# A change to a kernel

A Trainium2 kernel in Tile for eight cores. Each change is traced through the code before it is run; then its result is given, and at the end why.

## The inputs

From the reference program:

~~~python
D_MODEL = 1024
BATCH = 1
SEQ = 1024
DEPTH = 2
N_A_LAYERS = DEPTH // 2
N_B_LAYERS = DEPTH - N_A_LAYERS
MEM_TOKENS = 256
MEM_HEADS = 4
MEM_HEAD_DIM = 64
MEM_WIDTH = MEM_HEADS * MEM_HEAD_DIM
CONV_CH = D_MODEL - MEM_WIDTH
CONV_WIDTH = 31
MIX_WIDTH_A = CONV_CH + MEM_WIDTH
SB_HEADS = 4
SB_HEAD_DIM = 128
SB_WIDTH = SB_HEADS * SB_HEAD_DIM
MIX_WIDTH_B = SB_WIDTH + MEM_WIDTH
Q_BLOCK = 128
N_GROUPS = 4
EXPERTS_PER_GROUP = 4
EXPERT_TOP_K = 2
EXPERT_HIDDEN = D_MODEL // 8
EPS = 1e-6
kernel_name = "yoco_conformer_stickbreak_hmoe"
~~~

The reference program's inputs, by name, type and shape, before any split over the cores:

~~~text
x: bfloat16 [1, 1024, 1024]
mem: bfloat16 [1, 256, 1024]
mem_norm_g: bfloat16 [1024]
mix_norm_g: bfloat16 [2, 1024]
ffn_norm_g: bfloat16 [2, 1024]
w_in_a: bfloat16 [1, 1024, 1792]
conv_w: bfloat16 [1, 31, 768]
conv_ln_g: bfloat16 [1, 768]
conv_ln_b: bfloat16 [1, 768]
w_out_a: bfloat16 [1, 1024, 1024]
w_in_b: bfloat16 [1, 1024, 768]
sb_q_norm_g: bfloat16 [1, 128]
w_out_b: bfloat16 [1, 768, 1024]
kv_norm_g: bfloat16 [1024]
w_kv: bfloat16 [1024, 1024]
sb_k_norm_g: bfloat16 [128]
w_mem_kv: bfloat16 [2, 1024, 512]
mem_q_norm_g: bfloat16 [2, 64]
mem_k_norm_g: bfloat16 [2, 64]
router_g_w: bfloat16 [2, 1024, 4]
router_g_b: bfloat16 [2, 4]
router_e_w: bfloat16 [2, 4, 1024, 4]
router_e_b: bfloat16 [2, 4, 4]
moe_w_in: bfloat16 [2, 4, 4, 1024, 256]
moe_w_down: bfloat16 [2, 4, 4, 128, 1024]
~~~

## The kernel

This version passes the check below.

~~~python
import numpy as np
import ml_dtypes
from concourse import mybir
import concourse.bass as bass
BF = mybir.dt.bfloat16
F32 = mybir.dt.float32
ACT = mybir.ActivationFunctionType
OP = mybir.AluOpType
AX = mybir.AxisListType
G8 = [list(range(8))]
ALL8 = ("core_a", "core_b", "hbm")
EPS = 1e-6
CAP = 32
def input_shard_spec():
    return {
        "x": (None, ALL8, None),
        "conv_w": (None, None, ALL8),
        "moe_w_in": (None, ("core_a", "core_b"), "hbm", None, None),
        "moe_w_down": (None, ("core_a", "core_b"), "hbm", None, None),
    }
def _consts():
    a = np.arange
    t = a(128)
    c = {}
    c["ident"] = np.eye(128)
    c["tl"] = (t[:, None] < t[None, :]).astype(float)
    c["us"] = (t[:, None] > t[None, :]).astype(float)
    c["ones"] = np.ones((128, 128))
    c["sel"] = (t[:, None] // 4 == a(32)[None, :]).astype(float)
    c["pm"] = (t[:, None] % 4 == a(4)[None, :]).astype(float)
    c["cm"] = (t[:, None] % 32 == a(32)[None, :]).astype(float)
    E = np.zeros((128, 4, 36))
    for s in range(4):
        for j in range(31):
            E[j, s, 30 - j + s] = 0.5
    c["E"] = E.reshape(128, 144)
    c["ioc"] = np.broadcast_to(a(32) - 128.0, (128, 32))
    c["dm0"] = (t[:, None] < a(64)[None, :]).astype(float)
    c["dm1"] = (t[:, None] < 64 + a(64)[None, :]).astype(float)
    off, parts, o = {}, [], 0
    for k, v in c.items():
        off[k] = (o, v.shape[1])
        o += v.shape[1]
        parts.append(v)
    return np.concatenate(parts, 1).astype(ml_dtypes.bfloat16), off
def kernel(tc, ins, outs):
    nc = tc.nc
    carr, coff = _consts()
    cdram = nc.inline_tensor(carr, name="kconsts")
    ids = (nc.sync.partition_id(), nc.gpsimd.partition_id())
    most = _model(tc, ins, outs, carr, coff, cdram, ids, 1)
    with tc.If(most > CAP):
        _model(tc, ins, outs, carr, coff, cdram, ids, 128 // CAP)
def _model(tc, ins, outs, carr, coff, cdram, ids, rounds):
    nc = tc.nc
    V, S, T, P, SP = nc.vector, nc.scalar, nc.tensor, nc.gpsimd, nc.sync
    pid, ppid = ids
    with tc.sbuf_pool(name="w", bufs=1) as wp, tc.sbuf_pool(name="a", bufs=1) as ap, \
            tc.sbuf_pool(name="tmp", bufs=2) as tp, tc.psum_pool(name="ps", bufs=4) as pp:
        def bank(dt=F32, shape=None):
            return pp.tile([128, 512] if dt == F32 else [128, 1024], dt, name="bk", tag="bk")
        def acc():
            return pp.tile([128, 512], F32, name="acc", tag="acc")
        def warm(n, lhs=None):
            b = bank()
            lhs = C("ident") if lhs is None else lhs
            for _ in range(n):
                T.matmul(b[0:lhs.shape[1], :], lhsT=lhs, rhs=cst[:, 0:512], start=True, stop=True)
        def small(shape, dt=F32, name="sm", bufs=2, tag=None):
            return tp.tile(shape, dt, name=name, tag=tag or name, bufs=bufs)
        xs = ap.tile([128, 1024], BF, name="xs")
        SP.dma_start(out=xs[:], in_=ins["x"][0])
        cst = wp.tile([128, carr.shape[1]], BF, name="cst")
        SP.dma_start(out=cst[:], in_=cdram[:, :])
        def C(k):
            o, n = coff[k]
            return cst[:, o:o + n]
        memt = ap.tile([128, 2, 1024], BF, name="memt", tag="t4a")
        P.dma_start(out=memt[:], in_=ins["mem"][0].rearrange("(b p) d -> p b d", p=128))
        wa = wp.tile([128, 8, 2, 96], BF, name="wa")
        win = ins["w_in_a"][0].rearrange("(k p) n -> p k n", p=128)
        P.dma_start(out=wa[:, :, 0, :], in_=win[:, :, bass.ds(ppid * 96, 96)])
        P.dma_start(out=wa[:, :, 1, :], in_=win[:, :, bass.ds(ppid * 96 + 768, 96)])
        gr = wp.tile([64, 128], BF, name="gr")
        grow = {"mix0": (0, 8), "mix1": (8, 8), "ffn0": (16, 8), "ffn1": (24, 8), "kv": (32, 8), "memn": (40, 8),
                "clg": (48, 6), "clb": (54, 6), "sbq": (60, 1), "sbk": (61, 1)}
        for n_, (r0, src) in enumerate(((0, ins["mix_norm_g"].rearrange("l (k p) -> (l k) p", p=128)), (40, ins["mem_norm_g"].rearrange("(k p) -> k p", p=128)),
                        (16, ins["ffn_norm_g"].rearrange("l (k p) -> (l k) p", p=128)), (32, ins["kv_norm_g"].rearrange("(k p) -> k p", p=128)),
                        (48, ins["conv_ln_g"][0].rearrange("(k p) -> k p", p=128)), (54, ins["conv_ln_b"][0].rearrange("(k p) -> k p", p=128)),
                        (60, ins["sb_q_norm_g"][0:1, :]), (61, ins["sb_k_norm_g"].rearrange("(k p) -> k p", p=128)))):
            (SP if n_ < 4 else S).dma_start(out=gr[r0:r0 + src.shape[0], :], in_=src)
        eps1 = wp.tile([128, 8], F32, name="mhalf")
        V.memset(eps1[:], -0.5)
        wsm0 = small([128, 8], name="wsm0")
        S.activation(wsm0[:], eps1[:], ACT.Square)
        wb = wp.tile([31, 96], BF, name="wb")
        SP.dma_start(out=wb[:], in_=ins["conv_w"][0])
        wmk = wp.tile([128, 8, 2, 64], BF, name="wmk")
        lsel, hsel = pid // 4, pid % 4
        wmkv = ins["w_mem_kv"].rearrange("l (k p) n -> p (l k) n", p=128)
        for kv in range(2):
            SP.dma_start(out=wmk[:, :, kv, :], in_=wmkv[:, bass.ds(lsel * 8, 8), bass.ds(hsel * 64 + 256 * kv, 64)])
        mg = wp.tile([128, 2, 64], BF, name="mg")
        for i, nm in enumerate(("mem_q_norm_g", "mem_k_norm_g")):
            SP.dma_start(out=mg[:, i, :], in_=ins[nm][bass.ds(lsel, 1), :].to_broadcast([128, 64]))
        wq0 = wp.tile([128, 8, 256], BF, name="wq0", tag="wq")
        SP.dma_start(out=wq0[:], in_=win[:, :, 1536:1792])
        rb = wp.tile([128, 2, 20], BF, name="rb")
        rw = wp.tile([128, 2, 8, 20], BF, name="rw")
        gfr = [wp.tile([128, 1024], BF, name="gfr0", tag="gfr")]
        woa = wp.tile([128, 8, 1024], BF, name="woa", tag="wo")
        wi0 = wp.tile([128, 2, 8, 256], BF, name="wi0")
        wd0 = wp.tile([128, 2, 1024], BF, name="wd0")
        wkv = wp.tile([128, 8, 1024], BF, name="wkv")
        wib = wp.tile([128, 8, 768], BF, name="wib")
        wi, wd = [wi0], [wd0]
        def gated(src, *parts):
            for dst, in_ in parts:
                c_ = dst
                while len(c_.shape) > 2:
                    c_ = c_[:, 0]
                P.tensor_copy(c_[0:1, 0:1], src)
            for dst, in_ in parts:
                SP.dma_start(out=dst, in_=in_)
        def moe_parts(l):
            return [(wi[l][:, e], ins["moe_w_in"][l, 0, e].rearrange("(k p) n -> p k n", p=128)) for e in range(2)] + \
                [(wd[l][:], ins["moe_w_down"][l, 0].rearrange("e p n -> p e n"))]
        def row_parts(w, src, step):
            v = src.rearrange("(k p) n -> p k n", p=128)
            return [(w[:, k:k + step], v[:, k:k + step]) for k in range(0, v.shape[1], step)]
        def collective(out, in_, **kw):
            red = "reduce" in kw
            with tc.collective(replica_groups=G8, shared_outs=[out], shared_ins=[in_] if red else [], sems=1) as cc:
                inc = cc.remote_dma_broadcast_einops(out, in_, remote_sem=cc.sems[0], **kw)
                cc.wait_inc(cc.sems[0], inc, acquire=[out], acquire_for_writing=[in_] if red else [])
        def rsqrt(out, ss, n, width=1):
            t = small([128, width], name="rsq%d" % width)
            V.tensor_scalar(t[:], ss, 1.0 / n, EPS, OP.mult, OP.add)
            P.tensor_tensor(out, t[:], eps1[:, 0:width], OP.pow)
        def row_rstd(x_ap, n):
            junk = small([128, 1024], BF, name="junk", bufs=1)
            ss = small([128, 1], name="ss")
            S.activation(junk[:, 0:n], x_ap, ACT.Square, accum_out=ss[:])
            r_ = small([128, 1], name="rstd")
            rsqrt(r_[:], ss[:], n)
            return r_
        def transpose8(dst, src, gain=None, n=8, eng=None):
            b = bank(BF)
            for k in range(n):
                T.transpose(b[:, 128 * k:128 * k + 128], src[:, 128 * k:128 * k + 128], C("ident"))
            bv = b[:, 0:128 * n].rearrange("p (k t) -> p k t", k=n)
            if gain is None:
                h = n // 2
                V.tensor_copy(dst[:, 0:h], bv[:, 0:h])
                (V.tensor_copy if eng is V else S.copy)(dst[:, h:n], bv[:, h:n])
            else:
                V.tensor_tensor(dst[:], bv, gain.unsqueeze(2).to_broadcast([128, n, 128]), OP.mult)
        front = tc.manual_schedule(engines={mybir.EngineType.PE, mybir.EngineType.Activation, mybir.EngineType.DVE, mybir.EngineType.Pool})
        front.__enter__()
        identf = wp.tile([128, 128], F32, name="identf")
        V.tensor_copy(identf[:], C("ident"))
        def split(src, hi, lo, eng=V):
            S.copy(hi, src)
            eng.tensor_tensor(lo, src, hi, OP.subtract)
        gT = wp.tile([128, 64], F32, name="gT")
        def gain(nm):
            o, n = grow[nm]
            return gT[:, o:o + n]
        hTx = ap.tile([128, 1026], BF, name="hT0")
        hTl = ap.tile([128, 8, 128], BF, name="hTl", tag="da0")
        hTh = hTx[:, 0:1024].rearrange("p (k t) -> p k t", k=8)
        hb_ = bank(BF)
        for k in range(8):
            T.transpose(hb_[:, 128 * k:128 * k + 128], xs[:, 128 * k:128 * k + 128], C("ident"))
        hv = hb_[:].rearrange("p (k t) -> p k t", k=8)
        rx = row_rstd(xs[:], 1024)
        P.tensor_copy(hTx[:, 1024:1025], rx[:])
        P.tensor_tensor(hTx[:, 1025:1026], rx[:], hTx[:, 1024:1025], OP.subtract)
        mT = small([128, 2, 8, 128], BF, name="mT", bufs=1, tag="moexT")
        mms = small([128, 2], name="mms")
        def mem_tr(b):
            b_ = bank(BF)
            for k in range(8):
                T.transpose(b_[:, 128 * k:128 * k + 128], memt[:, b, 128 * k:128 * k + 128], C("ident"))
            for i in range(2):
                (S.copy if b else V.tensor_copy)(mT[:, b, 4 * i:4 * i + 4], b_[:, 512 * i:512 * i + 512].rearrange("p (k t) -> p k t", k=4))
        def mem_sq(b):
            junk = small([128, 1024], BF, name="junk", bufs=1)
            S.activation(junk[:], memt[:, b], ACT.Square, accum_out=mms[:, b:b + 1])
        gb = bank(BF)
        T.transpose(gb[:, 0:62], gr[0:62, :], C("ident")[0:62, 0:62])
        V.tensor_copy(gT[:, 0:62], gb[:, 0:62])
        V.tensor_tensor(hTh[:, 0:4], hv[:, 0:4], gain("mix0")[:, 0:4].unsqueeze(2).to_broadcast([128, 4, 128]), OP.mult)
        for k in range(4, 8):
            S.activation(hTh[:, k], hv[:, k], ACT.Copy, scale=gain("mix0")[:, k:k + 1])
        mem_tr(0)
        mem_sq(0)
        hall = ap.tile([128, 8, 1026], BF, name="hall", tag="big16")
        hl2 = [hall[:, :, 0:512], hall[:, :, 512:1026]]
        with tc.collective(replica_groups=G8, shared_outs=hl2, sems=2) as cc:
            incs = [cc.remote_dma_broadcast_einops(hl2[i], hTx[:, 512 * i:512 + 514 * i], remote_sem=cc.sems[i], repeat="R p f -> S p R f") for i in range(2)]
            for i in range(2):
                cc.wait_inc(cc.sems[i], incs[i], acquire=[hl2[i]])
        mem_tr(1)
        tw = wp.tile([128, 3, 36, 32], BF, name="tw", tag="w8")
        eb = bank()
        wr = small([128, 3, 36], BF, name="wr")
        Ev = C("E").rearrange("p (s j) -> p s j", s=4)
        for g in range(3):
            for s in range(4):
                T.matmul(eb[32 * s:32 * s + 32, 36 * g:36 * g + 36], lhsT=wb[:, 32 * g:32 * g + 32], rhs=Ev[0:31, s, :], start=True, stop=True)
        V.tensor_copy(wr[:], eb[:, 0:108].rearrange("p (g j) -> p g j", g=3))
        def twg(g, eng):
            eng.tensor_tensor(tw[:, g], C("cm").unsqueeze(1).to_broadcast([128, 36, 32]),
                              wr[:, g].unsqueeze(2).to_broadcast([128, 36, 32]), OP.mult)
        twg(0, V)
        twg(2, P)
        warm(5)
        wmh = wp.tile([128, 2, 8, 128], BF, name="wmh", tag="rc0")
        wmv = wmk[:].rearrange("p k a n -> p k (a n)")
        g_ = gain("memn")
        for k in range(8):
            S.activation(wmh[:, 0, k], wmv[:, k], ACT.Copy, scale=g_[:, k:k + 1])
            V.scalar_tensor_tensor(wmh[:, 1, k], wmv[:, k], g_[:, k:k + 1], wmh[:, 0, k], OP.mult, OP.subtract)
        mb = bank()
        for k in range(8):
            for j in range(2):
                for b in range(2):
                    T.matmul(mb[:, 128 * b:128 * b + 128], lhsT=mT[:, b, k, :], rhs=wmh[:, j, k],
                             start=(k + j + b == 0), stop=(k == 7 and j == 1), skip_group_check=True)
        mem_sq(1)
        twg(1, V)
        rm = small([128, 2], name="rm")
        rsqrt(rm[:], mms[:], 1024, 2)
        for k in range(8):
            V.scalar_tensor_tensor(hTl[:, k], hv[:, k], gain("mix0")[:, k:k + 1], hTh[:, k], OP.mult, OP.subtract)
        wag = wa[:].rearrange("p k a n -> p k (a n)")
        pbs = [acc() for _ in range(4)]
        def uproj(s, half):
            pb = pbs[s // 2]
            for k in range(4 * half, 4 * half + 4):
                T.matmul(pb[:, 192 * (s % 2):192 * (s % 2) + 192], lhsT=hall[:, s, 128 * k:128 * k + 128], rhs=wag[:, k, :],
                         start=(k == 0 and s % 2 == 0), stop=(k == 7), skip_group_check=True)
        for s in range(8):
            uproj(s, 0)
        def mem_attn(l, qb, rtok, dst, dlo=None):
            qv = qb.rearrange("p (h d) -> p h d", h=4)
            qs = small([128, 2, 4, 2, 64], BF, name="mqs", bufs=1)
            S.copy(qs[:, 0], qv.unsqueeze(2).to_broadcast([128, 4, 2, 64]))
            V.tensor_tensor(qs[:, 1], qv.unsqueeze(2).to_broadcast([128, 4, 2, 64]), qs[:, 0], OP.subtract)
            sq = small([128, 64], BF, name="msq", bufs=1)
            ss = small([128, 4], name="mqss")
            for h in range(4):
                S.activation(sq[:], qb[:, 64 * h:64 * h + 64], ACT.Square, scale=rtok, accum_out=ss[:, h:h + 1])
            rq = small([128, 4], name="mqr")
            rsqrt(rq[:], ss[:], 64, 4)
            yield
            tb = bank(BF)
            for j in range(2):
                for h in range(4):
                    T.transpose(tb[:, 512 * j + 128 * h:512 * j + 128 * h + 128], qs[:, j, h].rearrange("p a d -> p (a d)"), C("ident"))
            qT = small([128, 2, 4, 128], BF, name="mqT", bufs=1)
            V.tensor_copy(qT[:, 0], tb[:, 0:512].rearrange("p (a t) -> p a t", a=4))
            S.copy(qT[:, 1], tb[:, 512:1024].rearrange("p (a t) -> p a t", a=4))
            V.tensor_scalar(rq[:], rq[:], rtok, None, OP.mult)
            yield
            sb = [bank(), bank()]
            mx = small([128, 4], name="mmx")
            for h in range(4):
                for i in range(2):
                    T.matmul(sb[h // 2][:, 256 * (h % 2):256 * (h % 2) + 256], lhsT=qT[:, i, h, :], rhs=mall[:, 4 * l + h, 0:256],
                             start=(i == 0), stop=(i == 1))
            pe = small([128, 4, 256], BF, name="mpe", bufs=1)
            sm = small([128, 4], name="msum")
            nb = small([128, 4], name="mnb")
            for pr in range(2):
                V.tensor_reduce(mx[:, 2 * pr:2 * pr + 2], sb[pr][:].rearrange("p (h m) -> p h m", h=2), AX.X, OP.max)
                V.scalar_tensor_tensor(nb[:, 2 * pr:2 * pr + 2], mx[:, 2 * pr:2 * pr + 2], -1.0, rq[:, 2 * pr:2 * pr + 2], OP.mult, OP.mult)
                for h in (2 * pr, 2 * pr + 1):
                    S.activation(pe[:, h], sb[pr][:, 256 * (h % 2):256 * (h % 2) + 256], ACT.Exp,
                                 bias=nb[:, h:h + 1], scale=rq[:, h:h + 1], accum_out=sm[:, h:h + 1])
            yield
            rs = small([128, 4], name="mrec")
            V.reciprocal(rs[:], sm[:])
            pn = small([128, 4, 256], BF, name="mpn", bufs=1)
            for h in range(4):
                V.tensor_scalar(pn[:, h], pe[:, h], rs[:, h:h + 1], None, OP.mult)
            yield
            pT = small([128, 8, 128], BF, name="mpT", bufs=1)
            transpose8(pT, pn[:].rearrange("p h m -> p (h m)"), eng=V if l else S)
            yield
            ob = bank()
            for h in range(4):
                sl = slice(64 * (h % 2), 64 * (h % 2) + 64)
                todo = [(b, j) for b in range(2) for j in range(2 - l)]
                for i, (b, j) in enumerate(todo):
                    o = 256 + 128 * b + 64 * j
                    T.matmul(ob[sl, 128 * (h // 2):128 * (h // 2) + 128], lhsT=mall[:, 4 * l + h, o:o + 64], rhs=pT[:, 2 * h + b, :],
                             start=(i == 0), stop=(i == len(todo) - 1))
            ov = ob[:, 0:256].rearrange("p (a t) -> p a t", a=2)
            if dlo is None:
                V.tensor_copy(dst, ov)
            else:
                split(ov, dst, dlo)
            yield
        mixA = ap.tile([128, 10, 128], BF, name="mixA")
        up = ap.tile([128, 3, 264], BF, name="up")
        P.memset(up[:, :, 0:8], 0.0)
        rall = small([128, 8], name="rall")
        V.tensor_tensor(rall[:].unsqueeze(2), hall[:, :, 1024:1025], hall[:, :, 1025:1026], OP.add)
        rh = small([128, 8], name="rhalf")
        V.tensor_scalar(rh[:], rall[:], 0.5, None, OP.mult)
        pmr = small([128, 8, 4], name="pmr", bufs=1)
        V.tensor_tensor(pmr[:], C("pm").unsqueeze(1).to_broadcast([128, 8, 4]), rall[:].unsqueeze(2).to_broadcast([128, 8, 4]), OP.mult)
        mss = small([128, 2], name="mss")
        mjk = small([128, 64], name="mjk")
        for b in range(2):
            S.activation(mjk[:], mb[:, 128 * b:128 * b + 64], ACT.Square, scale=rm[:, b:b + 1], accum_out=mss[:, b:b + 1])
        mgp = small([128, 64], name="mgp")
        V.scalar_tensor_tensor(mgp[:], mg[:, 0], 0.125, mg[:, 1], OP.mult, OP.mult)
        mrs = small([128, 2], name="mrs")
        rsqrt(mrs[:], mss[:], 64, 2)
        clh = wp.tile([128, 12], F32, name="clh")
        o_, _ = grow["clg"]
        V.tensor_scalar(clh[:], gT[:, o_:o_ + 12], 0.5, None, OP.mult)
        sbg = wp.tile([128, 1], F32, name="sbg")
        V.scalar_tensor_tensor(sbg[:], gain("sbq"), float(128 ** -0.5), gain("sbk"), OP.mult, OP.mult)
        mkv = ap.tile([128, 2, 2, 64], BF, name="mkv")
        mpay = ap.tile([128, 512], BF, name="mpay")
        mkf = small([128, 2, 64], name="mkf")
        mvf = small([128, 2, 64], name="mvf")
        ub = [bank(), bank()]
        qab = bank()
        cmks = []
        def m_k0():
            V.tensor_tensor(mrs[:], mrs[:], rm[:], OP.mult)
            for b in range(2):
                V.scalar_tensor_tensor(mkf[:, b], mb[:, 128 * b:128 * b + 64], mrs[:, b:b + 1], mgp[:], OP.mult, OP.mult)
            S.copy(mkv[:, :, 0], mkf[:])
        mpv = mpay[:, 256:512].rearrange("p (b j n) -> p b j n", b=2, j=2)
        def m_v0():
            V.tensor_tensor(mkv[:, :, 1], mkf[:], mkv[:, :, 0], OP.subtract)
            for b in range(2):
                V.tensor_scalar(mvf[:, b], mb[:, 128 * b + 64:128 * b + 128], rm[:, b:b + 1], None, OP.mult)
            S.copy(mpv[:, :, 0], mvf[:])
        def m_v1():
            V.tensor_tensor(mpv[:, :, 1], mvf[:], mpv[:, :, 0], OP.subtract)
        steps = {0: m_k0, 1: m_v0, 2: m_v1}
        def sel(s):
            for g in range(3):
                dst = ub[0][:, 256 * g + 32 * s:256 * g + 32 * s + 32] if g < 2 else ub[1][:, 32 * s:32 * s + 32]
                T.matmul(dst, lhsT=cmks[s][:, g].rearrange("p s c -> p (s c)"), rhs=C("sel"), start=True, stop=True)
        for s in range(8):
            if s % 2 == 0:
                uproj(s, 1)
                uproj(s + 1, 1)
            pb = pbs[s // 2][:, 192 * (s % 2):192 * (s % 2) + 192]
            th = small([128, 96], F32, name="glut", bufs=4)
            S.activation(th[:], pb[:, 96:192], ACT.Tanh, scale=rh[:, s:s + 1])
            cg = small([128, 3, 1, 32], F32, name="gluc", bufs=4)
            V.scalar_tensor_tensor(cg[:].rearrange("p g o c -> p (g o c)"), th[:], 1.0, pb[:, 0:96], OP.add, OP.mult)
            cmk = small([128, 3, 4, 32], BF, name="glum", bufs=4)
            V.tensor_tensor(cmk[:], cg[:].to_broadcast([128, 3, 4, 32]),
                            pmr[:, s:s + 1].unsqueeze(3).to_broadcast([128, 3, 4, 32]), OP.mult)
            cmks.append(cmk)
            for j in range(2):
                T.matmul(qab[:, 0:256], lhsT=(hTl if j else hTh)[:, s, :], rhs=wq0[:, s, :], start=(s == 0 and j == 0), stop=(s == 7 and j == 1))
            if s >= 2:
                sel(s - 2)
            if s in steps:
                steps[s]()
            if s == 3:
                mtb = bank(BF)
                for b in range(2):
                    T.transpose(mtb[:, 128 * b:128 * b + 128], mkv[:, b, 0:2].rearrange("p j n -> p (j n)"), C("ident"))
                V.tensor_copy(mpay[:, 0:256], mtb[:, 0:256])
                mall = ap.tile([128, 8, 512], BF, name="mall", tag="mall")
                collective(mall[:], mpay[:], repeat="R p f -> S p R f")
                SP.dma_start(out=rb[:, :, 0:4], in_=ins["router_g_b"][:, :].unsqueeze(0).to_broadcast([128, 2, 4]))
                for l in range(2):
                    SP.dma_start(out=rb[:, l, 4:20], in_=ins["router_e_b"][l:l + 1].rearrange("o g e -> o (g e)").to_broadcast([128, 16]))
                    if l == 0:
                        SP.dma_start(out=gfr[0][:], in_=ins["ffn_norm_g"][0:1, :].to_broadcast([128, 1024]))
                    SP.dma_start(out=rw[:, l, :, 0:4], in_=ins["router_g_w"][l].rearrange("(k p) n -> p k n", p=128))
                    for g in range(4):
                        SP.dma_start(out=rw[:, l, :, 4 + 4 * g:8 + 4 * g], in_=ins["router_e_w"][l, g].rearrange("(k p) n -> p k n", p=128))
                gated(mall[0:1, 0, 0:1], *row_parts(woa, ins["w_out_a"][0], 4))
        sel(6)
        sel(7)
        S.copy(up[:, 0:2, 8:264], ub[0][:].rearrange("p (g t) -> p g t", g=2))
        V.tensor_copy(up[:, 2, 8:264], ub[1][:, 0:256])
        rwf = wp.tile([128, 2, 8, 20], F32, name="rwf")
        for l in range(2):
            P.tensor_tensor(rwf[:, l], rw[:, l], gain("ffn%d" % l).unsqueeze(2).to_broadcast([128, 8, 20]), OP.mult)
        mem0 = mem_attn(0, qab[:, 0:256], rx[:], mixA[:, 6:8, :], mixA[:, 8:10, :])
        next(mem0)
        cv = ap.tile([128, 2, 4, 96], F32, name="cv", tag="t5")
        for i in range(2):
            cb = bank()
            for g in range(3):
                for m in range(9):
                    T.matmul(cb[:, 128 * g:128 * g + 128], lhsT=up[:, g, bass.ds(8 - m + i, 128, 2)],
                             rhs=tw[:, g, 4 * m:4 * m + 4, :].rearrange("p a c -> p (a c)"), start=(m == 0), stop=(m == 8))
            cbv = cb[:, 0:384].rearrange("p (g a c) -> p a g c", g=3, a=4)
            (S.copy if i else V.tensor_copy)(cv[:, i].rearrange("p a (g c) -> p a g c", g=3), cbv)
            if i == 0:
                next(mem0)
        lnx = ap.tile([128, 8, 96], F32, name="lnx", tag="rca")
        collective(lnx[:], cv[:].rearrange("q i p c -> q (i p) c"), rearrange="R (S t) a c -> S (t a) R c")
        next(mem0)
        gated(lnx[0:1, 0, 0:1], *(moe_parts(0) + row_parts(wkv, ins["w_kv"], 4) + row_parts(wib, ins["w_in_b"][0], 4)))
        lf = lnx[:].rearrange("p r c -> p (r c)")
        st = small([128, 2, 6], name="bst")
        for i in range(2):
            V.bn_stats(st[:, i], lf[:, 384 * i:384 * i + 384])
        mv = small([128, 2], name="bmv")
        V.bn_aggr(mv[:], st[:].rearrange("p a b -> p (a b)"))
        pin = small([128, 2], BF, name="pin")
        V.tensor_copy(pin[:], mv[:])
        warm(4, pin[:])
        lr = small([128, 1], name="lrs")
        rsqrt(lr[:], mv[:, 1:2], 1)
        ln = ap.tile([128, 768], F32, name="ln", tag="da1")
        V.tensor_scalar(ln[:], lf, mv[:, 0:1], lr[:], OP.subtract, OP.mult)
        next(mem0)
        lbs = [bank(), bank()]
        for k in range(6):
            T.transpose(lbs[k // 3][:, 128 * (k % 3):128 * (k % 3) + 128], ln[:, 128 * k:128 * k + 128], identf[:])
        lth = ap.tile([128, 6, 128], F32, name="lth", tag="rc0")
        ly = ap.tile([128, 6, 128], F32, name="ly", tag="rc1")
        V.tensor_tensor(ly[:, 0:3], lbs[0][:, 0:384].rearrange("p (k t) -> p k t", k=3),
                        clh[:, 0:3].unsqueeze(2).to_broadcast([128, 3, 128]), OP.mult)
        V.tensor_tensor(ly[:, 0:3], ly[:, 0:3], clh[:, 6:9].unsqueeze(2).to_broadcast([128, 3, 128]), OP.add)
        for k in range(3, 6):
            S.activation(ly[:, k], lbs[1][:, 128 * (k - 3):128 * (k - 3) + 128], ACT.Identity, scale=clh[:, k:k + 1], bias=clh[:, 6 + k:7 + k])
        for h in range(2):
            sl = slice(3 * h, 3 * h + 3)
            S.activation(lth[:, sl], ly[:, sl], ACT.Tanh)
            V.scalar_tensor_tensor(mixA[:, sl, :], lth[:, sl], 1.0, ly[:, sl], OP.add, OP.mult)
        next(mem0)
        def out_proj(order, w, xin, xout, inps=False, mid=None):
            bs = [acc(), acc()]
            for i in range(2):
                if inps:
                    T.matmul(bs[i][:], lhsT=C("ident"), rhs=xin[:, 512 * i:512 * i + 512], start=True, stop=False)
            for n, (lhs, k) in enumerate(order):
                if n == 3 and mid is not None:
                    next(mid)
                for i in range(2):
                    T.matmul(bs[i][:], lhsT=lhs, rhs=w[:, k, 512 * i:512 * i + 512], start=(n == 0 and not inps), stop=(n == len(order) - 1))
            for i in range(2):
                if inps:
                    (S.copy if i else V.tensor_copy)(xout[:, 512 * i:512 * i + 512], bs[i][:])
                else:
                    V.tensor_tensor(xout[:, 512 * i:512 * i + 512], bs[i][:], xin[:, 512 * i:512 * i + 512], OP.add)
        x1 = ap.tile([128, 1024], F32, name="x1", tag="x1")
        out_proj([(mixA[:, k, :], k if k < 8 else k - 2) for k in (0, 1, 2, 3, 4, 5, 6, 7, 8, 9)], woa, xs, x1, True, mem0)
        front.__exit__(None, None, None)
        wi1 = wp.tile([128, 2, 8, 256], BF, name="wi1", tag="w8")
        wd1 = wp.tile([128, 2, 1024], BF, name="wd1", tag="wq")
        wi.append(wi1)
        wd.append(wd1)
        wob = wp.tile([128, 6, 1024], BF, name="wob", tag="wo")
        cnt = ap.tile([128, 4], F32, name="cnt")
        most = []
        def moe(l, xin, emit):
            xTf = small([128, 8, 128], F32, name="moexT", bufs=1)
            ss = small([128, 2], name="moess")
            for hf in range(2):
                junk = small([128, 1024], BF, name="junk", bufs=1)
                S.activation(junk[:, 0:512], xin[:, 512 * hf:512 * hf + 512], ACT.Square, accum_out=ss[:, hf:hf + 1])
                b = bank()
                for k in range(4):
                    T.transpose(b[:, 128 * k:128 * k + 128], xin[:, 512 * hf + 128 * k:512 * hf + 128 * k + 128], identf[:])
                (S.copy if hf else V.tensor_copy)(xTf[:, 4 * hf:4 * hf + 4], b[:].rearrange("p (k t) -> p k t", k=4))
            st_ = small([128, 1], name="moest")
            V.tensor_scalar(st_[:], ss[:, 0:1], ss[:, 1:2], 1.0 / 1024, OP.add, OP.mult)
            V.tensor_scalar(st_[:], st_[:], EPS, None, OP.add)
            rr = small([128, 1], name="moerr")
            P.tensor_tensor(rr[:], st_[:], eps1[:, 0:1], OP.pow)
            xn = small([128, 1024], BF, name="moexn", bufs=1)
            lgb = bank()
            for k in range(8):
                T.matmul(lgb[:, 0:20], lhsT=xTf[:, k, :], rhs=rwf[:, l, k], start=(k == 0), stop=(k == 7))
            pinr = small([128, 1], BF, name="pinr")
            P.tensor_copy(pinr[:], rr[:])
            warm(4, pinr[:])
            lg = small([128, 20], name="lg")
            V.scalar_tensor_tensor(lg[:], lgb[:, 0:20], rr[:], rb[:, l], OP.mult, OP.add)
            for hf in range(2):
                xr = small([128, 512], F32, name="moexr", bufs=1)
                S.activation(xr[:], xin[:, 512 * hf:512 * hf + 512], ACT.Copy, scale=rr[:])
                P.tensor_tensor(xn[:, 512 * hf:512 * hf + 512], xr[:], gfr[l][:, 512 * hf:512 * hf + 512], OP.mult)
            gm = small([128, 1], name="gmx")
            V.tensor_reduce(gm[:], lg[:, 0:4], AX.X, OP.max)
            goh = small([128, 4], name="goh")
            V.tensor_scalar(goh[:], lg[:, 0:4], gm[:], -1.0, OP.is_ge, OP.add)
            me = small([128, 4, 4], name="mel")
            V.scalar_tensor_tensor(me[:], goh[:].unsqueeze(2).to_broadcast([128, 4, 4]), 1e30,
                                   lg[:, 4:20].rearrange("p (g e) -> p g e", g=4), OP.mult, OP.add)
            mef = me[:].rearrange("p g e -> p (g e)")
            t8 = small([128, 8], name="top8")
            V.max(t8[:], mef)
            m2 = small([128, 16], BF, name="m2")
            V.tensor_scalar(m2[:], mef, t8[:, 1:2], None, OP.is_ge)
            pb = bank()
            T.matmul(pb[:, 0:16], lhsT=C("tl"), rhs=m2[:], start=True, stop=True)
            pos = small([128, 16], BF, name="pos")
            V.scalar_tensor_tensor(pos[:], m2[:], -128.0, pb[:, 0:16], OP.mult, OP.add)
            pv = pos[:].rearrange("p (r e) -> p e r", e=2)
            cb_ = bank()
            T.matmul(cb_[:, 0:16], lhsT=C("ones"), rhs=m2[:], start=True, stop=True)
            V.tensor_reduce(cnt[:, l:l + 1], cb_[:, 0:16], AX.X, OP.max)
            if l:
                V.tensor_reduce(cnt[:, 2:3], cnt[:, 0:2], AX.X, OP.max)
            for rnd in range(rounds):
                if rnd:
                    V.tensor_scalar(pos[:], pos[:], -32.0, None, OP.add)
                sh = small([128, 2, 8, 32], BF, name="shot", bufs=1)
                for e in range(2):
                    V.tensor_tensor(sh[:, e], C("ioc").unsqueeze(1).to_broadcast([128, 8, 32]),
                                    pv[:, e].unsqueeze(2).to_broadcast([128, 8, 32]), OP.is_equal)
                dsf = [ap.tile([128, 8, 256 + e], BF, name="dsp%d" % e, tag="da%d" % e) for e in range(2)]
                rcf = [ap.tile([128, 8, 256 + e], BF, name="rcv%d" % e, tag="rc%d" % e)[:] for e in range(2)]
                dsp, rcv = ([t[:, :, 0:256].rearrange("p r (k s) -> p r k s", k=8) for t in ts] for ts in (dsf, rcf))
                V.tensor_copy(dsf[1][:, :, 256:257], cnt[:, 2 * l:2 * l + 1].unsqueeze(1).to_broadcast([128, 8, 1]))
                with tc.collective(replica_groups=G8, shared_outs=rcf, sems=2) as cc:
                    incs = []
                    for e in range(2):
                        for kk in range(4):
                            db = bank()
                            for j in range(2):
                                k = 2 * kk + j
                                T.matmul(db[:, 256 * j:256 * j + 256], lhsT=xn[:, 128 * k:128 * k + 128], rhs=sh[:, e].rearrange("p r c -> p (r c)"), start=True, stop=True)
                            dv = db[:].rearrange("p (j r s) -> p r j s", j=2, r=8)
                            (S.copy if kk % 2 else V.tensor_copy)(dsp[e][:, :, 2 * kk:2 * kk + 2, :], dv)
                        incs.append(cc.remote_dma_broadcast_einops(rcf[e], dsf[e][:], remote_sem=cc.sems[e], rearrange="R p S f -> S p R f"))
                    warm(3, dsp[0][:, 0, 6, :])
                    for e in range(2):
                        cc.wait_inc(cc.sems[e], incs[e], acquire=[rcf[e]])
                if rnd == 0:
                    ngm = small([128, 2], name="ngm")
                    V.tensor_scalar(ngm[:, 0:1], gm[:], -1.0, None, OP.mult)
                    V.tensor_scalar(ngm[:, 1:2], t8[:, 0:1], -1.0, None, OP.mult)
                    eg = small([128, 4], name="eg")
                    sg = small([128, 2], name="sg")
                    S.activation(eg[:], lg[:, 0:4], ACT.Exp, bias=ngm[:, 0:1], accum_out=sg[:, 0:1])
                    ee = small([128, 16], name="ee")
                    S.activation(ee[:], mef, ACT.Exp, bias=ngm[:, 1:2])
                    em = small([128, 16], name="em")
                    V.tensor_tensor(em[:], ee[:], m2[:], OP.mult)
                    V.tensor_reduce(sg[:, 1:2], em[:], AX.X, OP.add)
                    sp_ = small([128, 1], name="sgp")
                    V.scalar_tensor_tensor(sp_[:], sg[:, 0:1], 2.0, sg[:, 1:2], OP.mult, OP.mult)
                    ri = small([128, 1], name="sgr")
                    V.reciprocal(ri[:], sp_[:])
                    gt = small([128, 16], BF, name="gates")
                    V.tensor_scalar(gt[:], em[:], ri[:], None, OP.mult)
                wc = small([128, 2, 2, 8, 16], BF, name="wcm", bufs=1)
                gv = gt[:].rearrange("p (r e) -> p e r", e=2)
                for e in range(2):
                    for i in range(2):
                        V.tensor_tensor(wc[:, e, i], sh[:, e, :, 16 * i:16 * i + 16], gv[:, e].unsqueeze(2).to_broadcast([128, 8, 16]), OP.mult)
                wcT = small([128, 4, 128], BF, name="wcT", bufs=1)
                transpose8(wcT, wc[:].rearrange("p e i r c -> p (e i r c)"), n=4)
                ysb = [ap.tile([128, 2, 1024], BF, name="ysb%d" % e, tag="da%d" % e) for e in range(2)]
                yrc = ap.tile([128, 2, 2, 1024], BF, name="yrc", tag="mall" if l else "big16")
                if l == 0 and rnd == 0:
                    yv.append(yrc)
                with tc.collective(replica_groups=G8, shared_outs=[yrc[:, 0], yrc[:, 1]], sems=2) as cc:
                    incs = []
                    for e in range(2):
                        hb = [bank(), bank()]
                        for half in range(2):
                            for k in range(8):
                                T.matmul(hb[half][:, 0:256], lhsT=wi[l][:, e, k, 128 * half:128 * half + 128],
                                         rhs=rcv[e][:, :, k, :], start=(k == 0), stop=(k == 7))
                        tha = small([128, 256], BF, name="moeth")
                        S.activation(tha[:], hb[0][:, 0:256], ACT.Tanh, scale=0.5)
                        t1 = small([128, 256], BF, name="moet1")
                        V.scalar_tensor_tensor(t1[:], tha[:], 1.0, hb[0][:, 0:256], OP.add, OP.mult)
                        act = small([128, 2, 8, 16], BF, name="moeact")
                        for i in range(2):
                            V.tensor_tensor(act[:, i], t1[:].rearrange("p (r i c) -> p r i c", r=8, i=2)[:, :, i],
                                            hb[1][:, 0:256].rearrange("p (r i c) -> p r i c", r=8, i=2)[:, :, i], OP.mult)
                        for i in range(2):
                            for hf in range(2):
                                yb = bank()
                                T.matmul(yb[:], lhsT=act[:, i].rearrange("p r c -> p (r c)"), rhs=wd[l][:, e, 512 * hf:512 * hf + 512], start=True, stop=True)
                                (V.tensor_copy if hf else S.copy)(ysb[e][:, i, 512 * hf:512 * hf + 512], yb[:])
                        incs.append(cc.remote_dma_broadcast_einops(yrc[:, e], ysb[e][:], remote_sem=cc.sems[e], rearrange="R (S c) k d -> S (R c) k d"))
                    warm(3, ysb[1][:, 0, 0:32])
                    for e in range(2):
                        cc.wait_inc(cc.sems[e], incs[e], acquire=[yrc[:, e]])
                ob = [acc(), acc()]
                for e in range(2):
                    for hf in range(2):
                        for i in range(2):
                            T.matmul(ob[hf][:], lhsT=wcT[:, 2 * e + i, :], rhs=yrc[:, e, i, 512 * hf:512 * hf + 512], start=(e + i == 0), stop=(e + i == 2))
                if rnd + 1 < rounds:
                    for hf in range(2):
                        V.tensor_tensor(xin[:, 512 * hf:512 * hf + 512], ob[hf][:], xin[:, 512 * hf:512 * hf + 512], OP.add)
            if l and rounds == 1:
                seen = ap.tile([128, 1], mybir.dt.int32, name="seen")
                V.tensor_reduce(seen[:], rcf[1][:, :, 256:257].rearrange("p r o -> p (r o)"), AX.X, OP.max)
                most.append(nc.values_load(seen[0:1, 0:1], min_val=0, max_val=128))
            emit(ob)
        x2 = ap.tile([128, 1024], F32, name="x2", tag="t4a")
        yv = []
        def emit0(ob):
            for hf in range(2):
                V.tensor_tensor(x2[:, 512 * hf:512 * hf + 512], ob[hf][:], x1[:, 512 * hf:512 * hf + 512], OP.add)
        moe(0, x1, emit0)
        gfr.append(wp.tile([128, 1024], BF, name="gfr1", tag="gfr"))
        SP.dma_start(out=gfr[1][:], in_=ins["ffn_norm_g"][1:2, :].to_broadcast([128, 1024]))
        gated(yv[0][0:1, 1, 0, 0:1], *(moe_parts(1) + row_parts(wob, ins["w_out_b"][0], 3)))
        backb = tc.manual_schedule(engines={mybir.EngineType.PE, mybir.EngineType.Activation, mybir.EngineType.DVE})
        backb.__enter__()
        lb16 = ap.tile([128, 3, 8, 128], BF, name="lb16", tag="big16")
        sT, h2T, h2l = lb16[:, 0], lb16[:, 1], lb16[:, 2]
        tb2 = [bank(), bank()]
        for k in range(8):
            T.transpose(tb2[k // 4][:, 128 * (k % 4):128 * (k % 4) + 128], x2[:, 128 * k:128 * k + 128], identf[:])
        for hf in range(2):
            ho = 1 - hf
            for k in range(4 * ho, 4 * ho + 4):
                S.activation(sT[:, k], tb2[ho][:, 128 * (k % 4):128 * (k % 4) + 128], ACT.Copy, scale=gain("kv")[:, k:k + 1])
            V.tensor_tensor(h2T[:, 4 * hf:4 * hf + 4], tb2[hf][:].rearrange("p (k t) -> p k t", k=4),
                            gain("mix1")[:, 4 * hf:4 * hf + 4].unsqueeze(2).to_broadcast([128, 4, 128]), OP.mult)
            for k in range(4 * hf, 4 * hf + 4):
                V.scalar_tensor_tensor(h2l[:, k], tb2[hf][:, 128 * (k % 4):128 * (k % 4) + 128], gain("mix1")[:, k:k + 1], h2T[:, k], OP.mult, OP.subtract)
        r2 = row_rstd(x2[:], 1024)
        kb, qb, vb, mqb = acc(), acc(), acc(), acc()
        for k in range(8):
            for j in range(2):
                T.matmul(mqb[:, 0:256], lhsT=lb16[:, 1 + j, k, :], rhs=wib[:, k, 512:768], start=(k == 0 and j == 0), stop=(k == 7 and j == 1))
        snd = ap.tile([128, 2560], BF, name="snd", tag="t5")
        s_kq = snd[:, 0:1536].rearrange("p (h s f) -> p h s f", h=4, s=2)
        s_v = snd[:, 1536:2560].rearrange("p (h s f) -> p h s f", h=4, s=2)
        rca = ap.tile([128, 2560], BF, name="rca", tag="rca")
        r_kq = rca[:, 0:1536].rearrange("p (r f) -> p r f", r=8)
        r_v = rca[:, 1536:2560].rearrange("p (r f) -> p r f", r=8)
        def head_norm(b_, nm):
            sq = small([128, 128], BF, name="hsq", bufs=1)
            ss = small([128, 4], name="hss")
            for h in range(4):
                S.activation(sq[:], b_[:, 128 * h:128 * h + 128], ACT.Square, scale=r2[:], accum_out=ss[:, h:h + 1])
            rq = small([128, 4], name="hrs")
            rsqrt(rq[:], ss[:], 128, 4)
            yield
            V.tensor_scalar(rq[:], rq[:], r2[:], None, OP.mult)
            o = small([128, 4, 128], BF, name=nm, bufs=1)
            V.tensor_tensor(o[:], b_[:].rearrange("p (h d) -> p h d", h=4), rq[:].unsqueeze(2).to_broadcast([128, 4, 128]), OP.mult)
            yield
            tb_ = bank(BF)
            for h in range(4):
                T.transpose(tb_[:, 128 * h:128 * h + 128], o[:, h], C("ident"))
            yield tb_[:, 0:512].rearrange("p (h t) -> p h t", h=4)
        mixB = ap.tile([128, 2, 128], BF, name="mixB")
        with tc.collective(replica_groups=G8, shared_outs=[r_kq, r_v], sems=2) as cc:
            mem1 = mem_attn(1, mqb[:, 0:256], r2[:], mixB[:])
            next(mem1)
            for k in range(8):
                T.matmul(qb[:], lhsT=h2T[:, k, :], rhs=wib[:, k, 0:512], start=(k == 0), stop=(k == 7))
            qn = head_norm(qb, "qhat")
            next(qn)
            for k in range(8):
                T.matmul(kb[:], lhsT=sT[:, k, :], rhs=wkv[:, k, 0:512], start=(k == 0), stop=(k == 7))
            next(mem1)
            kn = head_norm(kb, "khat")
            next(kn)
            next(qn)
            qt = next(qn)
            for s in range(2):
                V.tensor_scalar(s_kq[:, :, s, 128:192], qt[:, :, 64 * s:64 * s + 64], sbg[:], None, OP.mult)
            next(mem1)
            for k in range(8):
                T.matmul(vb[:], lhsT=sT[:, k, :], rhs=wkv[:, k, 512:1024], start=(k == 0), stop=(k == 7))
            next(kn)
            kt = next(kn)
            for s in range(2):
                V.tensor_copy(s_kq[:, :, s, 0:128], kt)
            inc0 = cc.remote_dma_broadcast_einops(r_kq, s_kq.rearrange("p h s f -> p (h s) f"), remote_sem=cc.sems[0], rearrange="R p S f -> S p R f")
            for s in range(2):
                S.activation(s_v[:, :, s, :], vb[:].rearrange("p (h d) -> p h d", h=4), ACT.Copy, scale=r2[:])
            inc1 = cc.remote_dma_broadcast_einops(r_v, s_v.rearrange("p h s f -> p (h s) f"), remote_sem=cc.sems[1], rearrange="R p S f -> S p R f")
            warm(3)
            cc.wait_inc(cc.sems[0], inc0, acquire=[r_kq])
            cc.wait_inc(cc.sems[1], inc1, acquire=[r_v])
        next(mem1)
        next(mem1)
        wsm = small([128, 1], name="wsm")
        S.activation(wsm[:], s_v[:, 0, 1, 0:1], ACT.Softplus)
        next(mem1)
        dmk = wp.tile([128, 64], BF, name="dmk")
        o0, _ = coff["dm0"]
        SP.dma_start(out=dmk[:], in_=cdram[:, bass.ds((pid % 2) * 64 + o0, 64)])
        place = {0: (0, 0), 1: (1, 0), 2: (2, 0), 3: (3, 0), 5: (3, 320), 4: (4, 0), 6: (4, 256), 7: (4, 384)}
        wid = {0: 512, 1: 448, 2: 384, 3: 512, 4: 448}
        sp = ap.tile([128, 5, 512], BF, name="spl", tag="t5")
        uw = ap.tile([128, 2, 5, 512], BF, name="unwt", tag="big16")
        un, wt = uw[:, 0], uw[:, 1]
        for bkx in (4, 3, 2, 1, 0):
            zb = bank()
            mem = [b for b in range(8) if place[b][0] == bkx]
            for b in mem:
                o = place[b][1]
                n = 64 * (8 - b)
                T.matmul(zb[:, o:o + n], lhsT=r_kq[:, b, 0:128], rhs=r_kq[:, b:8, 128:192], start=True, stop=True)
            S.activation(sp[:, bkx, 0:wid[bkx]], zb[:, 0:wid[bkx]], ACT.Softplus)
            S.activation(un[:, bkx, 0:wid[bkx]], zb[:, 0:wid[bkx]], ACT.Softplus, scale=-1.0)
            for b in mem:
                o = place[b][1]
                V.tensor_tensor(sp[:, bkx, o:o + 64], sp[:, bkx, o:o + 64], dmk[:], OP.mult)
        atb = acc()
        for n_, bkx in enumerate((4, 3, 2, 1, 0)):
            rvb = bank()
            mem = [b for b in range(8) if place[b][0] == bkx]
            for b in mem:
                o = place[b][1]
                n = 64 * (8 - b)
                T.matmul(rvb[:, o:o + n], lhsT=C("ident"), rhs=un[:, bkx, o:o + n], start=True, stop=False)
                for b2 in range(7, b, -1):
                    x_, y_ = place[b2]
                    n2 = 64 * (8 - b2)
                    T.matmul(rvb[:, o + n - n2:o + n], lhsT=C("ones"), rhs=sp[:, x_, y_:y_ + n2], start=False, stop=False)
                T.matmul(rvb[:, o:o + n], lhsT=C("us"), rhs=sp[:, bkx, o:o + n], start=False, stop=True)
            S.activation(wt[:, bkx, 0:wid[bkx]], rvb[:, 0:wid[bkx]], ACT.Exp, scale=-1.0)
            for b in mem:
                o = place[b][1]
                V.tensor_tensor(wt[:, bkx, o:o + 64], wt[:, bkx, o:o + 64], dmk[:], OP.mult)
        order = [b for bkx in (4, 3, 2, 1, 0) for b in range(8) if place[b][0] == bkx]
        for i_, b in enumerate(order):
            x_, y_ = place[b]
            n = 64 * (8 - b)
            T.matmul(atb[:, 512 - n:512], lhsT=r_v[:, b, :], rhs=wt[:, x_, y_:y_ + n], start=(i_ == 0), stop=(i_ == 7), skip_group_check=True)
        backb.__exit__(None, None, None)
        ao = ap.tile([128, 8, 64], BF, name="ao")
        V.tensor_copy(ao[:], atb[:].rearrange("p (r t) -> p r t", r=8))
        art = ap.tile([128, 8, 64], BF, name="art")
        collective(art[:], ao[:], rearrange="R p S f -> S p R f")
        x3 = ap.tile([128, 1024], F32, name="x3", tag="x1")
        out_proj([(mixB[:, k, :], 4 + k) for k in range(2)] + [(art[:, 2 * k:2 * k + 2, :].rearrange("p a t -> p (a t)"), k) for k in range(4)], wob, x2, x3)
        xo = ap.tile([128, 2, 512], BF, name="xo")
        xfb = ap.tile([128, 2, 8, 512], BF, name="xfb", tag="big16")
        o3 = outs[0][0].rearrange("(r p) d -> p r d", p=128)
        def emit1(ob):
            with tc.collective(replica_groups=G8, shared_outs=[xfb[:, 0], xfb[:, 1]], sems=2) as cc:
                incs = []
                for hf in range(2):
                    V.tensor_tensor(xo[:, hf], ob[hf][:], x3[:, 512 * hf:512 * hf + 512], OP.add)
                    incs.append(cc.remote_dma_broadcast_einops(xfb[:, hf], xo[:, hf], remote_sem=cc.sems[hf], repeat="R p f -> S p R f"))
                for hf in range(2):
                    cc.wait_inc(cc.sems[hf], incs[hf], acquire=[xfb[:, hf]])
            for hf in range(2):
                SP.dma_start(out=o3[:, :, 512 * hf:512 * hf + 512], in_=xfb[:, hf])
        moe(1, x3, emit1)
        return most[0] if most else None
~~~

## The check

Each version is built for the chip and then run in the instruction-level simulator with its race detector on. The run must end, and the outputs must be finite and agree with the reference within bounds. A version can fail by a data race, a semaphore race, a deadlock, NaN or inf, wrong values, a read of memory that it has not written, or a refusal by the build. The simulator fills memory that was never written with NaN and refuses most reads of bytes that still belong to an earlier tile. Tile gives a tile its slot at its first write; tiles of one tag take their slots in the order in which the code first writes them, while other ready work may be reordered; a deadlock over slots is found when the kernel is built. The race detector takes semaphore waits and drains, with what follows from them, as order. Queue order serves between TensorE's matmuls and transposes, except in the row-tile case below; on another engine it does not order a compute instruction's write after an earlier compute instruction's read, whatever the distance. It also counts as data races, when nothing orders them, two engines on one PSUM bank and 32-partition quadrant, reads included; two matmuls from different row tiles of one tiling mode into one bank and quadrant; and two Pool instructions in which different Q7 cores both read or both write the same 16 partitions, the cores being counted from each operand's start partition. A wait on an engine's compute instruction covers its earlier compute instructions. Most reads of SBUF or PSUM bytes last written under another tensor's name are refused, padding included.

## Change 1, to the kernel above

~~~diff
--- before.py
+++ after.py
@@ -2,6 +2,7 @@
 import ml_dtypes
 from concourse import mybir
 import concourse.bass as bass
+from concourse.replica_groups import get_cc_xor_peer_info
 BF = mybir.dt.bfloat16
 F32 = mybir.dt.float32
 ACT = mybir.ActivationFunctionType
@@ -745,14 +746,24 @@
         xfb = ap.tile([128, 2, 8, 512], BF, name="xfb", tag="big16")
         o3 = outs[0][0].rearrange("(r p) d -> p r d", p=128)
         def emit1(ob):
-            with tc.collective(replica_groups=G8, shared_outs=[xfb[:, 0], xfb[:, 1]], sems=2) as cc:
-                incs = []
+            left = ap.tile([128, 1], F32, name="left")
+            with tc.collective(replica_groups=G8, shared_outs=[xfb[:, 0], xfb[:, 1], left[:]], sems=3) as cc:
                 for hf in range(2):
                     V.tensor_tensor(xo[:, hf], ob[hf][:], x3[:, 512 * hf:512 * hf + 512], OP.add)
-                    incs.append(cc.remote_dma_broadcast_einops(xfb[:, hf], xo[:, hf], remote_sem=cc.sems[hf], repeat="R p f -> S p R f"))
-                for hf in range(2):
-                    cc.wait_inc(cc.sems[hf], incs[hf], acquire=[xfb[:, hf]])
-            for hf in range(2):
-                SP.dma_start(out=o3[:, :, 512 * hf:512 * hf + 512], in_=xfb[:, hf])
+                for arm in tc.SwitchCoreId([mybir.EngineType.Pool, mybir.EngineType.SP], n=128):
+                    r = arm.logical % 8
+                    to0 = [get_cc_xor_peer_info(arm.logical - r + q, q, node_id_4=arm.node_id_4) for q in range(8)]
+                    if r:
+                        for hf in range(2):
+                            cc.remote_dma(xfb[:, hf, r], xo[:, hf], remote_sem=cc.sems[hf], pid=to0[r].peer_pid,
+                                          routing_id=to0[r].peer_routing_id, dma_engine_mask=to0[r].peer_dma_mask)
+                    else:
+                        cc.wait_entry_barrier(synchronizes=[xfb[:, 0], xfb[:, 1]])
+                        for hf in range(2):
+                            cc.wait_inc(cc.sems[hf], sum(t.peer_dma_mask.bit_count() for t in to0[1:]), acquire=[xfb[:, hf]])
+                            SP.dma_start(out=o3[:, 0, 512 * hf:512 * hf + 512], in_=xo[:, hf])
+                            SP.dma_start(out=o3[:, 1:8, 512 * hf:512 * hf + 512], in_=xfb[:, hf, 1:8])
+                n_in = cc.remote_sem_update_broadcast(cc.sems[2], replica_group_size=8, release=[xfb[:, 0], xfb[:, 1]]).ins.remote_sem_inc()
+                cc.wait_inc(cc.sems[2], n_in, acquire=[left[:]])
         moe(1, x3, emit1)
         return most[0] if most else None
~~~

### Trace

1. The diff, in order.
   - Hunk 1 imports `get_cc_xor_peer_info`.
   - Hunk 2a adds `left`, `[128, 1]` F32, in pool `ap` under its own tag, adds `left[:]` to `shared_outs`, and raises `sems` from 2 to 3.
   - Hunk 2b drops the two broadcasts `repeat="R p f -> S p R f"` from `xo[:, hf]` into `xfb[:, hf]`, with their two waits.
   - Hunk 2c adds `tc.SwitchCoreId` over Pool and SP. Cores with `r` not 0 send `xo[:, hf]` to `xfb[:, hf, r]` on a peer; `r == 0` waits on `sems[0]` and `sems[1]` and issues four output DMAs.
   - Hunk 2d adds a semaphore broadcast on `sems[2]` and a wait on it.
   - Hunk 2e removes the two output DMAs that every core issued after the collective.

2. Peer arithmetic. The line is `to0 = [get_cc_xor_peer_info(arm.logical - r + q, q, ...) for q in range(8)]`. For logical 5, `r` is 5 and the base is 0; entry 5 asks for the peer of logical 5 under XOR 5, which is 0. For logical 7, 7 XOR 7 is 0. For logical 13, `r` is 5, the base is 8, and entry 5 asks for 13 XOR 5, which is 8. Each sender therefore names the group's first core. For `r == 0`, entries 1 to 7 describe the same seven routes as their senders see them. Sender and receiver evaluate one formula with equal arguments.

3. Semaphore counts on core 0. Could the wait expect a different number from what arrives? The wait is `sum(t.peer_dma_mask.bit_count() for t in to0[1:])`. Each sender passes `dma_engine_mask=to0[r].peer_dma_mask`, so a transfer runs on the engines of that mask. The Trainium skill's DMA page says that each participating engine's last descriptor posts a strongly ordered +1 after its data. If a remote transfer counts this way, seven transfers give exactly that sum, with no excess. The lines of `remote_dma` that would show a different remote increment are left out. On the printed lines the sum and the masks agree.

4. Sharing of semaphores. `sems[0]` receives only half 0 and `sems[1]` only half 1, so early completions of one half cannot fill the other's count. Within one half, seven senders share a semaphore, but the wait asks for the full total, and the total is reached only when every engine of every sender has posted. The hazard of an intermediate value named on the DMA page does not arise. On cores 1 to 7 neither semaphore is incremented or waited on.

5. Shapes. `xfb` is `[128, 2, 8, 512]`; `xfb[:, hf, r]` is `[128, 512]` and `xo[:, hf]` is `[128, 512]`, both bf16. `o3` is `[128, 8, 1024]`: `o3[:, 0, 512*hf : +512]` is `[128, 512]` against `xo[:, hf]`, and `o3[:, 1:8, ...]` is `[128, 7, 512]` against `xfb[:, hf, 1:8]`. For `hf` 0 the columns are 0 to 511, for `hf` 1 they are 512 to 1023. Rows `r*128 + p` match the original order, and block 0 is core 0's own result. Every element of core 0's output is written once per pass.

6. Bytes read. Is any byte of `xfb` read that nobody wrote? Slot 0 of each half is never sent, since only nonzero `r` sends. The output reads `1:8` only, and takes block 0 from `xo`, which VectorE writes in the line before the switch. All seven blocks read are written under the name `xfb` by senders.

7. Ordering of `xo`. VectorE writes `xo[:, 0]` and `xo[:, 1]`; Pool on the senders and SP on core 0 read them. These are tracked accesses of one tile in Tile, which generates the semaphores. On a second model pass, `xo` belongs to another pool instance, and its reuse waits for the accessors of the first.

8. Entry of remote writes. `xfb` has tag `big16`, earlier held by `uw`, `lb16`, `yrc` of layer 0 and `hall`. May a sender write core 0's slot while core 0 still reads `uw`? `xfb` is among `shared_outs`, which carries the readiness announcement that the passing broadcasts need as well. A sender's `remote_dma` is a call of the same `cc` object. Core 0 sends no data, so its arm consumes the readiness explicitly with `cc.wait_entry_barrier(synchronizes=[xfb[:, 0], xfb[:, 1]])`. The internals of the barrier are left out; the printed lines give each arm one use of it.

9. Deadlock. Core 0's SP waits for `sems[0]` before issuing the first pair of DMAs, then for `sems[1]`. Senders need only their own `xo` and the entry signal, and wait for nothing from core 0's arm. Core 0 then joins the broadcast on `sems[2]`, which each core issues after its arm, and all wait for `n_in`. No arm waits on `sems[2]` before the others can reach it. No cycle appears.

10. Exit. `release=[xfb[:, 0], xfb[:, 1]]` ties the update to the accesses of `xfb`: on core 0 the output reads. The wait `n_in` is the increment reported by the instruction itself for a group of 8. `acquire=[left[:]]` gives the wait a tile to own. Is `left` a read of unwritten bytes? No instruction reads `left`; its four bytes per partition are only named.

11. Space. `left` adds one padded small tile; growth is small. `sems=3` adds one semaphore. The second `_model` within `tc.If(most > CAP)` repeats the switch with the same engines; `most` comes from a maximum over the counts that all ranks sent, so all cores take one branch.

12. Who owns the output. Earlier every core wrote all 1024 rows to `outs[0]`; now only `r == 0` does. Would other cores' outputs be judged? `input_shard_spec` states only inputs, and the check says only "the outputs". If outputs are collected from each core, cores 1 to 7 hold unwritten memory, which is NaN. If core 0's copy is taken, nothing is missing. The deciding lines are left out. The code gathers to the group's first rank with care, which fits a harness that takes one copy of a replicated result.

13. Weighing. Peers, counts, shapes and unread slot 0 all agree, and no wait cycle was found. The riskiest new access is the senders' write to `xfb[:, hf, r]` in core 0's reused `big16` slot, closed by the entry barrier over `shared_outs` and by `wait_inc` with the full mask sum. The remaining doubt is the unwritten output on cores 1 to 7, which would show as NaN. The forecast is a pass.

Verdict before the run: it passes the check (chance of passing: 64 in 100).

### Result

The version passed the check.

## Why change 1 passed

A near version read memory that it had not written, or went out of bounds:

~~~text
concourse.bass_interp.WorkerFailure: Worker process crashed during simulation: 2 (exit code 1), 3 (exit code 1), 4 (exit code 1), 5 (exit code 1), 6 (exit code 1), 7 (exit code 1), 8 (exit code 1)
Worker 2 raised RuntimeError: Attempt to read data for sbuf tensor xfb_1371 (id: 195) accessed memory that's potentially conflicting with
- yrc_914 (line 568, id: 148)
- lb16_1025 (line 620, id: 156)
- unwt_1242 (line 702, 
~~~

From that version to this one:

~~~diff
--- before.py
+++ after.py
@@ -751,5 +751,5 @@
                 for hf in range(2):
                     V.tensor_tensor(xo[:, hf], ob[hf][:], x3[:, 512 * hf:512 * hf + 512], OP.add)
-                for arm in tc.SwitchCoreId([mybir.EngineType.Pool], n=128):
+                for arm in tc.SwitchCoreId([mybir.EngineType.Pool, mybir.EngineType.SP], n=128):
                     r = arm.logical % 8
                     to0 = [get_cc_xor_peer_info(arm.logical - r + q, q, node_id_4=arm.node_id_4) for q in range(8)]
@@ -762,9 +762,8 @@
                         for hf in range(2):
                             cc.wait_inc(cc.sems[hf], sum(t.peer_dma_mask.bit_count() for t in to0[1:]), acquire=[xfb[:, hf]])
+                            SP.dma_start(out=o3[:, 0, 512 * hf:512 * hf + 512], in_=xo[:, hf])
+                            SP.dma_start(out=o3[:, 1:8, 512 * hf:512 * hf + 512], in_=xfb[:, hf, 1:8])
                 n_in = cc.remote_sem_update_broadcast(cc.sems[2], replica_group_size=8, release=[xfb[:, 0], xfb[:, 1]]).ins.remote_sem_inc()
                 cc.wait_inc(cc.sems[2], n_in, acquire=[left[:]])
-            for hf in range(2):
-                SP.dma_start(out=o3[:, 0, 512 * hf:512 * hf + 512], in_=xo[:, hf])
-                SP.dma_start(out=o3[:, 1:8, 512 * hf:512 * hf + 512], in_=xfb[:, hf, 1:8])
         moe(1, x3, emit1)
         return most[0] if most else None
~~~

The easiest place to break is `xfb` on the seven cores that only send. There the tile is named, but nothing writes it: `cc.remote_dma(xfb[:, hf, r], ...)` lands on the group's first core. Any local read meets older bytes of tag `big16`.

This version keeps both output reads under the `else:` of `if r:`, so only `r == 0` executes `in_=xfb[:, hf, 1:8]`. On that core seven senders fill slots 1 to 7. Slot 0 is never sent, and `in_=xo[:, hf]` replaces it. `acquire=[xfb[:, hf]]` makes the `1:8` read wait for the announced sum of mask bits.

The near version issued the same DMAs after the switch, on every core. Workers 2 to 8 crashed, seven of them, likely the seven senders. Only worker 2's message is printed: "Attempt to read data for sbuf tensor xfb_1371" over `yrc_914`, `lb16_1025` and `unwt_1242`. These are earlier owners of `big16`; the printed list is cut off after them. Padding a semaphore at the join writes no data. Listing `mybir.EngineType.SP` in the switch goes with the DMAs moved into the arm.

The rule, from the check and the message: most reads of SBUF or PSUM bytes last written under another tensor's name are refused.

In the kernel before the change, the broadcasts with `repeat="R p f -> S p R f"` filled all eight slots on every core, so its unconditional reads were covered.

On a chip. No chip run of this version is shown, and a pass in the simulator leaves that open.

The trace in hindsight. The forecast was right. Step 6 decided it: core 0 reads only `1:8`, all written by senders, with the reads inside its arm (step 1).

Step 4, "On cores 1 to 7 neither semaphore is incremented or waited on", is false: the join pads the other arms up to core 0's count. Step 9, "Core 0's SP waits for `sems[0]` before issuing the first pair of DMAs", is false: `wait_inc` as called here holds no engine; only the `1:8` DMA reads the acquired buffer, while the other reads `xo`. Its "all wait for `n_in`" is loose for the same reason: nothing in this pass reads or writes `left`, so that count holds no engine at its line and is waited for by the end of the kernel.

Steps 3 and 8 rested on left-out lines about remote increments and the entry barrier; the pass shows neither fails this check. Step 12 guessed at the harness; its doubt about unwritten outputs on cores 1 to 7 is settled for this check.

To carry over. When a broadcast becomes a gather to one core, check that every later read of the receive tile lies in that core's arm and covers only slots that were sent, because the other cores' tile still holds earlier bytes.
